# A change to a kernel

A Trainium2 kernel in raw Bass. Each change is traced through the code before it is run; then its result is given, and at the end why.

## The inputs

From the reference program:

~~~python
D_MODEL = 1024
BATCH = 1
SEQ = 256
DEPTH = 1
GLA_HEADS = 4
GLA_DK = 64
GLA_DV = 128
GLA_RANK = 16
GLA_TAU = 16.0
GLA_CHUNK = 64
MOBA_HEADS = 8
MOBA_HD = 64
MOBA_BLOCK = 256
MOBA_TOPK = 3
MOBA_QCHUNK = 64
ROPE_THETA = 10000.0
MIX_WIDTH = GLA_HEADS * GLA_DV + MOBA_HEADS * MOBA_HD
IN_SPLITS = (GLA_HEADS * GLA_DK, GLA_HEADS * GLA_DK, GLA_HEADS * GLA_DV, GLA_HEADS * GLA_DV,
             GLA_RANK, MOBA_HEADS * MOBA_HD, MOBA_HEADS * MOBA_HD, MOBA_HEADS * MOBA_HD)
IN_WIDTH = sum(IN_SPLITS)
PEER_HEADS = 8
PEER_NKEYS = 128
PEER_N = PEER_NKEYS * PEER_NKEYS
PEER_QDIM = 256
PEER_TOPK = 16
PEER_TOKCHUNK = 128
EPS = 1e-6
DEPTH_2 = 2
PLE_DIM = 256
BLOCK = 128
SB_HEADS = 8
SB_DIM = 64
SB_WIDTH = SB_HEADS * SB_DIM
HG_HEADS = 4
HG_DK = 128
HG_DV = 128
HG_QK = HG_HEADS * HG_DK
HG_V = HG_HEADS * HG_DV
HG_CHUNK = 64
AB_SPLITS = [SB_WIDTH] * 3 + [HG_QK] * 2 + [HG_V] * 2
AB_IN = sum(AB_SPLITS)
AB_OUT = SB_WIDTH + HG_V
SW_HEADS = 16
SW_KV_HEADS = 4
def setup_inputs(seed=0):
    out = dict(first_inputs(seed))
    for name, value in second_inputs(seed + 1).items():
        if name != "x":
            out[name + "_2"] = value
    return out
def setup_inputs(seed=0):
    import zlib
    import numpy as np
    out = dict(_drawn_inputs(seed))
    spreads = {}
    factors = {'gla_b_alpha': 2.838,
     'gla_out_norm_w': 4.944,
     'moba_q_norm_w': 8.0,
     'moba_k_norm_w': 8.0,
     'mix_scale': 5.554,
     'norm2_w': 25.589,
     'mix_norm_2': 3.925,
     'hg_out_norm_2': 7.07,
     'q_norm_2': 8.0,
     'k_norm_2': 8.0,
     'sinks_2': 64.0,
     'ffn_norm_2': 3.456,
     'ffn_conv_b_2': 3.612,
     'ple_norm_2': 64.0,
     'rel_bias_2': 4.992}
    for name, (base, spread) in spreads.items():
        noise = np.random.default_rng([zlib.crc32(name.encode()), seed]).standard_normal(out[name].shape)
        drawn = base * np.exp(spread * noise) if base else spread * noise
        out[name] = __import__('jax').numpy.asarray(drawn.astype(out[name].dtype))
    for name, factor in factors.items():
        out[name] = (out[name] * factor).astype(out[name].dtype)
    return out
~~~

## The kernel

This version passes the check below. Parts that the changes do not touch are left out, as marked.

~~~python
from contextlib import ExitStack
import numpy as np
import concourse.bass as bass
from concourse import mybir
F32 = mybir.dt.float32
F32R = mybir.dt.float32r
U32 = mybir.dt.uint32
ALU = mybir.AluOpType
ACT = mybir.ActivationFunctionType
AX = mybir.AxisListType.X
P = 128
D = 1024
S = 256
TT = S // P
KC = D // P
EPS = 1e-6
NEG = -1e30
GH, GDK, GDV, GRANK, CH = 4, 64, 128, 16, 64
HD = 64
# ... lines 20 to 25 left out
BANK = 512
# ... lines 27 to 49 left out
J, N = {}, {}
_at = 0
for _name, _n in PLAN:
    J[_name], N[_name] = _at, _n
# ... lines 54 to 73 left out
def shape_constants():
# ... lines 75 to 89 left out
    half = HD // 2
# ... lines 91 to 117 left out
def build(nc, a, out, at):
    ctx = ExitStack()
    with ctx:
        sems = {}
        def sem(name):
            if name not in sems:
                sems[name] = ctx.enter_context(nc.semaphore(name))
            return sems[name]
        def sb(name, shape, dt=F32):
            return ctx.enter_context(nc.sbuf_tensor(name, shape, dt))
        SLOT, HALF = 4096, 2048
        O_RAW, O_HI, O_LO, O_SCR, O_XN, O_X, O_T, O_PROJ, O_A, O_B, O_END = np.cumsum(
# ... lines 130 to 134 left out
        RAW = place("weights_raw", [P, 2 * SLOT], O_RAW)
# ... lines 136 to 139 left out
        XN = place("x_norm", [P, TT, D], O_XN)
        X = place("x_res", [P, TT, D], O_X)
# ... lines 142 to 148 left out
        HHI = place("hidden_hi", [P, FT, S], O_PROJ, F32R)
        HLO = place("hidden_lo", [P, FT, S], O_SCR, F32R)
# ... lines 151 to 154 left out
        B = place("work_b", [P, 4096], O_B)
        PHI = place("ple_hi", [P, 2, S], O_B + 1024, F32R)
        PLO = place("ple_lo", [P, 2, S], O_B + 1536, F32R)
        C = sb("consts", [P, sum(n for _, n in at.values())])
# ... lines 159 to 164 left out
        SS = sb("stats", [P, 120])
        PS = ctx.enter_context(nc.psum_tensor("ps", [P, 8, BANK], F32))
# ... lines 167 to 169 left out
        ident, cum, suf, incl, ones = (const(n) for n in ("ident", "cum", "suf", "incl", "ones"))
# ... lines 171 to 173 left out
        MIX_COL = {0: 56, 1: None, 2: None}
# ... lines 175 to 177 left out
        PAIRS = (0, 1, 2, 3)
        MIX_PAIRS = {0: PAIRS, 1: PAIRS, 2: PAIRS}
# ... lines 180 to 189 left out
        PT = A[:, 2048:4096].rearrange("p (b t) -> p b t", t=P)
# ... lines 191 to 199 left out
        OUTN = M2[:, 1024:2048].rearrange("p (t n) -> p t n", t=TT)
        SQ = M2[:, 2048:3072].rearrange("p (t n) -> p t n", t=TT)
# ... lines 202 to 218 left out
        VROW = B[0:72, 1200:1328]
# ... lines 220 to 281 left out
        pe_done, evac_done = sem("pe_done"), sem("evac_done")
        raw_loaded = [sem(f"raw_loaded{h}") for h in range(9)]
        hi_ready = [sem(f"hi_ready{h}") for h in range(5)]
        lo_ready = [sem(f"lo_ready{h}") for h in range(5)]
        xn_ready = [sem(f"xn_ready{t}") for t in range(TT)]
        pair_loaded = [sem(f"pair_loaded{n}") for n in range(TOPK)]
        last_v_loaded = [sem(f"last_v_loaded{k}") for k in range(4)]
        def cols512(m, c0, n=512):
# ... lines 290 to 297 left out
        RING = 4
        UP_BODIES = FT // RING
        def halves(n):
            return (2 * n, 2 * n + 1)
# ... lines 302 to 329 left out
        pieces, holder, raw_holder, uses, dmas = {}, [None] * 5, [None] * 9, [0] * 5, [0] * 9
# ... lines 331 to 361 left out
        def split_hi(eng, copy, name, n):
# ... lines 363 to 366 left out
            copy(w.hi[:, :], w.raw[:, :]).then_inc(hi_ready[w.h], 1)
        def split_lo(eng, name, n):
            w = pieces[name, n]
            eng.wait_ge(raw_loaded[w.r], w.landed)
            eng.wait_ge(hi_ready[w.h], w.count)
            eng.tensor_tensor(w.lo[:, :], w.raw[:, :], w.hi[:, :].bitcast(F32), ALU.subtract).then_inc(lo_ready[w.h], 1)
        def window_stats(block, t):
            ss, rs, n = ((8, 56, 8), (104, 72, 8), (40, 48, 4))[block]
# ... lines 375 to 379 left out
        def _(sp):
            def free(name, n):
                b = pieces[name, n].raw_before
                if b is not None:
                    sp.wait_ge(hi_ready[pieces[b].h], pieces[b].count)
                    sp.wait_ge(lo_ready[pieces[b].h], pieces[b].count)
            def load(name, n):
                w = pieces[name, n]
                free(name, n)
                sp.dma_start(part(w.raw, w.src.shape[1]), w.src).then_inc(raw_loaded[w.r], 16)
            sp.dma_start(C[:, 0:P], a["c_small"][:, 0:P]).then_inc(sem("ident_loaded"), 16)
            for t in range(TT):
                sp.dma_start(X[:, t, :], a["x"][0, t * P:(t + 1) * P, :]).then_inc(sem(f"x_loaded{t}"), 16)
# ... lines 393 to 408 left out
            for dst, src in ((LB_GAIN, a["gla_out_norm_w"]), (HG_GAIN, a["hg_out_norm_2"]), (QK_GAIN[0], a["moba_q_norm_w"]),
                             (QK_GAIN[1], a["moba_k_norm_w"]), (QK_GAIN[2], a["q_norm_2"]), (QK_GAIN[3], a["k_norm_2"]),
# ... lines 411 to 416 stand in the diff
                load("wout", p)
            sp.wait_ge(evac_done, END["relb"])
# ... lines 419 to 421 left out
            for p in halves(1):
# ... lines 423 to 430 left out
            sp.wait_ge(pe_done, END["subk_rest"])
            load("query", 5)
# ... lines 433 to 440 stand in the diff
            for p in halves(0):
                load("about", p)
            sp.wait_ge(pe_done, END["hg_L5"])
            sp.wait_ge(sem("h_bexp"), 1)
            for p in halves(1):
                load("about", p)
            def ffn_loads(l):
                def load_up(h, col):
                    src = up_w[l].rearrange("(c p) (g n) -> p c g n", p=P, g=2)
                    dst = RAW[:, h * HALF:(h + 1) * HALF].rearrange("p (c g n) -> p c g n", c=KC, g=2)
                    for g in range(2):
                        sp.dma_start(dst[:, :, g, :], src[:, :, g, bass.ds(col, P)]).then_inc(raw_loaded[h], 16)
# ... lines 453 to 457 left out
                with sp.Fori(1, UP_BODIES) as i:
                    for q in range(RING):
                        w = pieces[f"up{l}", q]
                        sp.wait_ge(hi_ready[w.h], i + (w.count - 1))
                        sp.wait_ge(lo_ready[w.h], i + (w.count - 1))
# ... lines 463 to 487 left out
            for t in range(TT):
                sp.wait_ge(sem("ple_added"), 2 * TT + 2 * t + 2)
                sp.dma_start(out[0, t * P:(t + 1) * P, :], X[:, t, :]).then_inc(sem("out_written"), 16)
# ... lines 491 to 501 stand in the diff
            def chunk_keys(keys, decay, width, part):
                pool.tensor_tensor(keys, part, decay, ALU.mult).then_inc(sem("keys_decayed"), 1)
# ... lines 504 to 506 left out
                    pool.tensor_tensor(KSC[:, c, 0:width], keys[:, c // 2], rows, ALU.mult).then_inc(sem("kst_ready"), 1)
            def gated_gain(gain, gates):
# ... lines 509 to 514 stand in the diff
            pool.wait_ge(sem("gain_loaded"), 16 * 8)
            pool.wait_ge(pe_done, J["conv"] + 1)
            for n in range(2):
# ... lines 518 to 532 left out
            pool.tensor_tensor(XN[:, 0], XN[:, 0], N2W, ALU.mult).then_inc(sem("tokens_scaled"), 1)
            split("query", 2)
            def hold(s, value):
                pool.wait_ge(sem(s), value)
                if not isinstance(value, int):
                    pool.sem_inc(sem("gather_holds"))
# ... lines 539 to 542 left out
            def query_split(n):
                w = pieces["query", n]
                pool.wait_ge(hi_ready[w.h], w.count)
                pool.wait_ge(lo_ready[w.h], w.count)
            def first_pairs():
                pool.wait_ge(sem("idx_ready"), 1)
                last_use = {6: 1, 7: 1, 10: 2, 12: 3, 4: 4, 5: 4, 8: 5, 11: 6, 13: 6, 9: 7, 14: 7}
                for n in (0, 1, 2, 3, 6, 7, 10, 12, 4, 5, 8, 11, 13, 9, 14, 15):
# ... lines 551 to 557 left out
                    elif n in last_use:
                        pool.wait_ge(*pieces["query", last_use[n]].used)
# ... lines 560 to 575 left out
            pool.wait_ge(sem("rows_summed"), 4 * UNITS - 4)
            for n in range(12, 16):
                gather(pair_buf[n][:, 0:D], a["peer_u"][0], 1, n, pair_loaded[n])
# ... lines 579 to 587 stand in the diff
            pool.wait_ge(sem("h_silu"), 2)
            gated_gain(HG_GAIN, proj_ab[:, :, 3072:3584])
            for l in range(2):
                for n in range(2, RING):
                    split(f"up{l}", n)
                def hidden(i, tiles):
                    for q in range(tiles):
                        pool.wait_ge(sem("silu_done"), i * RING + (FT * l + q + 1))
                        g, u = CT[:, q, 0:S], CT[:, q, S:2 * S]
                        hi = HHI[:, :, :].rearrange("p c t -> p (c t)")[:, bass.ds(i * (RING * S) + q * S, S)]
                        lo = HLO[:, :, :].rearrange("p c t -> p (c t)")[:, bass.ds(i * (RING * S) + q * S, S)]
                        pool.tensor_tensor(hi, g, u, ALU.mult).then_inc(sem("hidden_hi_ready"), 1)
# ... lines 600 to 602 left out
                        pool.tensor_tensor(lo, g, hi.bitcast(F32), ALU.subtract).then_inc(sem("hidden_ready"), 1)
# ... lines 604 to 620 left out
        def _(act):
# ... lines 622 to 627 left out
            def root(dst, src, n):
                root_no[0] += 1
                act.wait_ge(sem("sumsq_ready"), root_no[0])
                nc.scalar.activation(dst, src, ACT.Sqrt, bias=eps_col, scale=1.0 / n).then_inc(rstd, 1)
            def x_hi(j, col=None, pairs=PAIRS, jobs=(0, 1, 2, 3)):
                for n in jobs:
                    m = pairs[n]
                    act.wait_ge(pe_done, j + n + 1)
                    if col is None:
                        ins = act.copy(XHI[:, 2 * m:2 * m + 2, :], PS[:, (j + n) % 8, :].rearrange("p (c t) -> p c t", c=2))
                    for c in range(0 if col is None else 2):
                        f = 2 * m + c
                        ins = nc.scalar.activation(XHI[:, f, :], PS[:, (j + n) % 8, c * S:(c + 1) * S], ACT.Copy,
                                                   scale=VEC[:, col + f:col + f + 1])
                    ins.then_inc(sem("x_hi_ready"), 1)
# ... lines 643 to 645 left out
            def norm_root(k, t, first, second):
                xn = XN_PLE if k in (4, 7) else XN
                root_of = 2 * norm_no[t] + t + 1
                norm_no[t] += 1
                act.wait_ge(*first)
                nc.scalar.activation(xn[:, t, 0:BANK], X[:, t, 0:BANK], ACT.Square,
                                     accum_out=SS[:, 96 + 2 * t:97 + 2 * t]).then_inc(sem("squares"), 1)
                act.wait_ge(*second)
                nc.scalar.activation(xn[:, t, BANK:D], X[:, t, BANK:D], ACT.Square,
                                     accum_out=SS[:, 97 + 2 * t:98 + 2 * t]).then_inc(sem("squares"), 1)
                act.wait_ge(sem("squares"), 2 * root_of - 1)
                nc.scalar.activation(SS[:, 100 + t:101 + t], SS[:, 96 + 2 * t:97 + 2 * t], ACT.Identity, bias=eps_col,
                                     scale=1.0 / D).then_inc(sem("half_mean"), 1)
                act.wait_ge(sem("squares"), 2 * root_of)
                act.wait_ge(sem("half_mean"), root_of)
                nc.scalar.activation(SS[:, 2 + t:3 + t], SS[:, 97 + 2 * t:98 + 2 * t], ACT.Sqrt, bias=SS[:, 100 + t:101 + t],
                                     scale=1.0 / D).then_inc(sem("norm_root"), 1)
                roots[k, t] = root_of
                if k in LATE:
                    return
                act.wait_ge(sem("norm_rstd"), root_of)
                for m in range(2):
                    cols = slice(m * BANK, (m + 1) * BANK)
                    nc.scalar.activation(xn[:, t, cols], X[:, t, cols], ACT.Copy, scale=SS[:, 2 + t:3 + t]).then_inc(xn_ready[t], 1)
            def added(job):
                return (evac_done, job + 1)
            def norm_hi(k, t, parts=(0, 1)):
                for half in parts:
                    j = J[f"norm{k}_{t}"] + half
                    act.wait_ge(pe_done, j + 1)
                    for c in range(4):
                        f = 4 * half + c
                        col = NORM_COL[k] + f
                        ins = nc.scalar.activation(XHI[:, f, t * P:(t + 1) * P], PS[:, j % 8, c * P:(c + 1) * P], ACT.Copy,
                                                   scale=VEC[:, col:col + 1])
                    ins.then_inc(sem("norm_hi_ready"), 1)
            def split(name, n):
                split_hi(act, act.copy, name, n)
            eps_col = SS[:, 95:96]
            rows = [("norm1_w", 8), ("mix_norm_2", 16), ("ffn_norm_2", 16), ("ple_norm_2", 16), ("mix_scale", 8), ("norm2_w", 8)]
            r = 0
            for name, n in rows:
                act.dma_start(VROW[r:r + n, :], a[name].rearrange("l (c p) -> (l c) p", p=P)).then_inc(sem("vec_loaded"), 16)
# ... lines 689 to 700 stand in the diff
            for p in range(2, 6):
                split("win", p)
# ... lines 703 to 705 left out
            def moba_root(n):
                root(SS[:, 56 + 16 * n:72 + 16 * n], SS[:, 8 + 16 * n:24 + 16 * n], HD)
# ... lines 708 to 721 left out
            act.wait_ge(evac_done, tile_job("win", 4, 1) + 1)
# ... lines 723 to 736 left out
            def weights_out(j, t, u=None):
                for m in range(2 * (t + 1)):
                    act.wait_ge(pe_done, j + m + 1)
                    act.wait_ge(evac_done, j + m)
                    dst = PT[:, 4 * m:4 * m + 4, :] if u is None else window_weights(u, 4 * m, 4)
                    act.copy(dst, PS[:, (j + m) % 8, :].rearrange("p (b t) -> p b t", b=4)).then_inc(evac_done, 1)
            for p in halves(0):
# ... lines 744 to 747 left out
            weights_out(J["mb_P1"], 1)
            def mixed(k, second):
# ... lines 750 to 764 stand in the diff
                norm_hi(k, 0)
                for piece in between:
                    split(*piece)
                norm_root(k, 1, *(added(tile_job(name, n, 1)) for n in range(2)))
                norm_hi(k, 1)
            mixed(0, "wout")
# ... lines 771 to 774 left out
            for m in range(3):
                j = J["subk_rest"] + m
                act.wait_ge(pe_done, j + 1)
                act.copy(SKT[:, 4 * m + 4:4 * m + 8, :], PS[:, j % 8, :].rearrange("p (b t) -> p b t", b=4)).then_inc(evac_done, 1)
            act.wait_ge(sem("head_done"), 2)
            act.copy(HEAD[:, 1], PS[:, J["query_0"] % 8, 0:2 * P]).then_inc(sem("head_copied"), 1)
# ... lines 781 to 789 left out
            def score_cols(m):
# ... lines 791 to 794 left out
                act.copy(SCORE_HEADS[:, t0:TT, 2 * m * P:2 * (m + 1) * P],
                         PS[:, j % 8, 2 * P * t0:].rearrange("p (t n) -> p t n", n=2 * P)).then_inc(evac_done, 1)
# ... lines 797 to 834 left out
            act.wait_ge(lo_ready[pieces["query", 4].h], pieces["query", 4].count)
# ... lines 836 to 859 left out
            norm_root(2, 0, added(J["peer_0"]), added(J["peer_0"] + 1))
            act_unit(UNITS - 2, 0)
            norm_hi(2, 0)
            act_unit(UNITS - 1, 1, last=True)
            split("ab", 1)
            sqrt_table()
# ... lines 866 to 873 stand in the diff
                act.wait_ge(sem("sb_z"), 4 + 2 * n)
                nc.scalar.activation(t, z, ACT.Abs).then_inc(sem("sb_abs"), 1)
# ... lines 876 to 903 left out
            for n in range(3, 6):
                for m in range(2):
# ... lines 906 to 908 left out
                    nc.scalar.activation(hE[n][:, m * BANK:(m + 1) * BANK], PS[:, j % 8, :], ACT.Exp).then_inc(evac_done, 1)
            act.wait_ge(evac_done, END["ab_6b"])
            nc.scalar.activation(hg, hg, ACT.Silu).then_inc(sem("h_silu"), 1)
# ... lines 912 to 928 left out
                def step(i, tiles, more):
                    def silu(q):
                        act.wait_ge(evac_done, i * 2 * RING + (j0 + 2 * q + 2))
                        nc.scalar.activation(CT[:, q, 0:S], CT[:, q, 0:S], ACT.Silu).then_inc(sem("silu_done"), 1)
                    for q in range(tiles):
                        if more is None or i:
                            act.wait_ge(sem("hidden_ready"), i * RING + (FT * l + q + 1 - RING))
                        act.wait_ge(pe_done, i * 2 * RING + (j0 + 2 * q + 2))
                        summed = more is None or i or q >= 2
                        if summed:
                            for o, b in up_parts(j0, q):
                                ins = act.copy(o, b[:, :, S:2 * S])
                            ins.then_inc(sem("low_copied"), 1)
                        if more is None:
                            w = pieces[f"up{l}", q]
                            act.wait_ge(raw_loaded[w.h], i * 32 + (w.landed + 32))
                            act.copy(w.hi[:, :], w.raw[:, :]).then_inc(hi_ready[w.h], 1)
                        else:
                            split(*more[q])
                        if summed:
                            act.wait_ge(sem("up_summed"), i * RING + ((FT - 2) * l + q - 1))
                        for g in range(2):
                            ins = nc.scalar.activation(CT[:, q, g * S:(g + 1) * S], PS[:, (j0 + 2 * q + g) % 8, 0:S], ACT.Identity,
                                                       bias=CONV[:, l, bass.ds(i * RING + (3 * 2 * FT + g * FT + q), 1)],
                                                       scale=CONV[:, l, bass.ds(i * RING + (2 * 2 * FT + g * FT + q), 1)])
                        ins.then_inc(sem("tap2_done"), 1)
                        if q:
                            silu(q - 1)
                    silu(tiles - 1)
# ... lines 958 to 969 left out
                act.wait_ge(sem("norm_rstd"), roots[4 + 3 * l, t])
# ... lines 971 to 1049 left out
        def _(v):
            own, counts = [0], {}
            def step(ins, s=None, wait=True):
                s = s or "dve_chain"
                counts[s] = counts.get(s, 0) + 1
                ins.then_inc(sem(s), 1)
                if wait:
                    v.wait_ge(sem(s), counts[s])
            def bank(j):
                v.wait_ge(pe_done, j + 1)
                return PS[:, j % 8, :]
            def freed(ins, j, wait=False):
                ins.then_inc(evac_done, 1)
                if wait:
                    v.wait_ge(evac_done, j + 1)
            def bc(ap, n, axis=2):
                x = ap.unsqueeze(axis)
                shape = list(x.shape)
                shape[axis] = n
                return x.broadcast_to(shape)
            norm_no = [0]
            def reciprocal_root(dst, src):
                norm_no[0] += 1
                v.wait_ge(sem("root_done"), norm_no[0])
                step(nc.vector.reciprocal(dst, src))
# ... lines 1075 to 1109 left out
            def norm_rstd(t):
                rstd_no[0] += 1
                v.wait_ge(sem("norm_root"), rstd_no[0])
                nc.vector.reciprocal(SS[:, 2 + t:3 + t], SS[:, 2 + t:3 + t]).then_inc(sem("norm_rstd"), 1)
            def norm_lo(k, t, parts=(0, 1)):
                v.wait_ge(evac_done, J[f"norm{k}_{t}"])
                for half in parts:
                    j = J[f"norm{k}_{t}"] + half
                    src = bank(j)
                    norm_hi_no[0] += 1
                    v.wait_ge(sem("norm_hi_ready"), norm_hi_no[0])
                    for c in range(4):
                        f = 4 * half + c
                        col = NORM_COL[k] + f
                        ins = nc.vector.scalar_tensor_tensor(out=XLO[:, f, t * P:(t + 1) * P], in0=src[:, c * P:(c + 1) * P],
                                                             scalar=VEC[:, col:col + 1],
                                                             in1=XHI[:, f, t * P:(t + 1) * P].bitcast(F32),
                                                             op0=ALU.mult, op1=ALU.subtract)
                    freed(ins, j)
# ... lines 1129 to 1146 left out
            def residual_norm(k, name, behind=None, last=None):
# ... lines 1148 to 1151 left out
                norm_lo(k, 0)
                if behind:
                    split_lo(v, *behind)
                residual(tile_job(name, 1, 1), 1, 1)
                norm_rstd(1)
                if last:
# ... lines 1158 to 1169 stand in the diff
                                    ALU.subtract).then_inc(sem("gr_lo_ready"), 1)
            def early_tables():
                freed(nc.vector.tensor_copy(GRT, bank(J["gr"])[0:GRANK, 0:S]), J["gr"])
                freed(nc.vector.tensor_copy(CONV[:, :, :], bank(J["conv"])[:, 0:8 * 2 * FT].rearrange("p (l n) -> p l n", l=2)),
                      J["conv"])
                v.wait_ge(sem("rel_loaded"), 48)
                freed(nc.vector.tensor_tensor(BROW, bank(J["relb"])[0:SWH, 0:384], OUTSIDE, ALU.add), J["relb"], wait=True)
                v.wait_ge(sem("const_loaded"), 16)
                v.wait_ge(sem("gain_loaded"), 16 * 8)
            half = HD // 2
            def head_norms(view, n, ss, rs, gain, rope=None, ready=None, waiting=None, between=None):
# ... lines 1181 to 1188 left out
                for t in range(TT):
# ... lines 1190 to 1203 left out
                    step(nc.vector.tensor_tensor(x1, x1c, x2s, ALU.subtract), wait=False)
# ... lines 1205 to 1212 left out
            def gla_gate():
# ... lines 1214 to 1217 left out
                freed(ins, J["alpha"], wait=True)
# ... lines 1219 to 1223 left out
            def gla_sums():
                freed(nc.vector.tensor_copy(gB_, bank(J["gla_cum"])), J["gla_cum"])
                freed(nc.vector.tensor_copy(gS, bank(J["gla_cum"] + 1)), J["gla_cum"] + 1)
                freed(nc.vector.tensor_copy(gDECR, bank(J["gla_dec"])[:, 0:8]), J["gla_dec"], wait=True)
            def queries_splits():
                for p in halves(3):
                    split_lo(v, "win", p)
# ... lines 1231 to 1248 stand in the diff
                att_no[0] += 1
                per = BANK // cols
                st = ATT(u)
                v.wait_ge(evac_done, j)
                for m in range(8 // per):
                    src = bank(j + m).rearrange("p (h s) -> p h s", h=per)
                    d = PB[u % 2][:, m * BANK:(m + 1) * BANK].rearrange("p (h s) -> p h s", h=per)
# ... lines 1256 to 1336 left out
            first = PS[:, J["score_first"] % 8, :]
# ... lines 1338 to 1462 left out
            v.sem_inc(sem("rows_summed"))
# ... lines 1464 to 1482 left out
            norm_lo(2, 0)
            vec_unit(UNITS - 1, 1, finish=False, start=False)
            v.wait_ge(sem("weights_ready"), 4 * UNITS)
            for k in range(4):
                v.wait_ge(last_v_loaded[k], 16)
                step(nc.vector.scalar_tensor_tensor(out=X[:, 1, :], in0=pair_buf[12 + k][:, D:2 * D], scalar=r_wt[:, 1, k:k + 1],
# ... lines 1489 to 1496 stand in the diff
            def h_abs():
                step(nc.vector.scalar_tensor_tensor(out=hLN, in0=hf, scalar=-1.0, in1=hf, op0=ALU.mult, op1=ALU.max), "h_abs")
            def h_log_f():
                v.wait_ge(sem("h_log"), 2)
                step(nc.vector.scalar_tensor_tensor(out=hf, in0=hf, scalar=0.0, in1=hLN, op0=ALU.min, op1=ALU.subtract), "h_logf")
# ... lines 1502 to 1504 left out
            def relative(n):
                L, bt, e, _, _ = level(n)
                ref = bt[:, :, L - 1:L].broadcast_to([P, 4 * S // (2 * L), 2 * L])
                step(nc.vector.tensor_tensor(e, bt, ref, ALU.subtract), "h_rel")
            def operands(n):
                L, _, e, qv, kv = level(n)
# ... lines 1511 to 1526 left out
            def sb_logits():
                at_add = at["before_add"][0]
                for m in range(6):
                    j = J["sb_Z"] + m
                    heads, cols = (2, S) if m < 4 else (4, P)
                    add = bc(C[:, at_add:at_add + cols], heads, 1)
                    z, src = (x.rearrange("p (h t) -> p h t", h=heads) for x in (A[:, m * BANK:(m + 1) * BANK], bank(j)))
                    freed(nc.vector.scalar_tensor_tensor(out=z, in0=src, scalar=HD ** -0.5, in1=add, op0=ALU.mult, op1=ALU.add), j, True)
                    v.sem_inc(sem("sb_z"))
# ... lines 1536 to 1590 left out
            operands(5)
            mask_level(4)
            mask_level(5)
# ... lines 1594 to 1602 stand in the diff
                norm_lo(k, 1)
                j0 = J[f"up{l}"]
                def conv(i, tiles, more):
                    for q in range(tiles):
# ... lines 1607 to 1611 left out
                        if more is None:
                            w = pieces[f"up{l}", (q - 1) % RING]
                            v.wait_ge(hi_ready[w.h], i + (w.count + (1 if q else 0)))
                            nc.vector.tensor_tensor(w.lo[:, :], w.raw[:, :], w.hi[:, :].bitcast(F32),
                                                    ALU.subtract).then_inc(lo_ready[w.h], 1)
# ... lines 1617 to 1671 left out
                    v.wait_ge(sem("norm_rstd"), rstd_no[0])
            vec_ffn(0, 3, "about")
            vec_ple(0, 4)
            def window_norm(block, t, ready=None, between=None):
# ... lines 1676 to 1678 left out
                ss, rs = window_stats(block, t)
                step(nc.vector.tensor_tensor(sq, x, x, ALU.mult))
                step(nc.vector.tensor_reduce(ss, sq, AX, ALU.add), "sumsq_ready")
# ... lines 1682 to 1712 left out
            first = att_no[0]
# ... lines 1714 to 1743 left out
        def _(pe):
            def bank(j):
                if j >= 8:
                    pe.wait_ge(evac_done, j - 7)
                return PS[:, j % 8, :]
            def spin(j, n, cols=S):
                b = bank(j)
                for _ in range(n):
                    pe.matmul(b[:, 0:cols], ident, C[:, 0:cols], start=True, stop=True)
            def transposes(j, blocks):
                b = bank(j)
                for n, src in enumerate(blocks):
                    ins = pe.transpose(b[:, n * P:(n + 1) * P], src, ident)
                ins.then_inc(pe_done, 1)
            def mixed_T(k, attended, recurrences):
                if k:
                    pe.wait_ge(evac_done, attended)
# ... lines 1761 to 1767 stand in the diff
                    transposes(J[f"mix{k}"] + n, [XN[:, t, (2 * m + c) * P:(2 * m + c + 1) * P] for c in range(2) for t in range(TT)])
            xn_no = [0, 0]
            def norm_T(k, t):
                xn = X if k in LATE else XN
                for half in range(2):
                    if k == 0:
                        pe.wait_ge(sem(f"x_loaded{t}"), 16)
                    elif k == 5:
                        pe.wait_ge(sem("ple_added"), 2 * t + half + 1)
                    elif k in LATE:
                        pe.wait_ge(evac_done, J[{2: "peer", 4: "down0", 7: "down1"}[k] + f"_{t}"] + half + 1)
                    else:
                        xn_no[t] += 1
                        pe.wait_ge(xn_ready[t], xn_no[t])
                    transposes(J[f"norm{k}_{t}"] + half, [xn[:, t, (4 * half + c) * P:(4 * half + c + 1) * P] for c in range(4)])
# ... lines 1783 to 1790 left out
                return bass.AP(x.tensor, x.offset, [list(x.ap[0]), [O_B + 2048 - O_T, 2], [1, S]])
            def split_weights(name, n, c):
# ... lines 1793 to 1799 stand in the diff
                    if half and between:
                        between()
                    if x_ready[half] is not None:
# ... lines 1803 to 1808 stand in the diff
                    ins.then_inc(pe_done, 1)
            def normed(k, t):
                return J[f"norm{k}_{t}"] + 1, J[f"norm{k}_{t}"] + 2
            def dense_chunk(name, n):
                for t in range(TT):
                    dense_tile(name, n, t)
            def residual_dense(name, k, ready, behind=None, between=None, behind_norm=None, idle=0):
# ... lines 1816 to 1825 left out
                norm_T(k, 0)
                dense_tile(name, 1, 1)
                if behind:
                    behind()
                spin(J[f"norm{k}_1"], idle)
                norm_T(k, 1)
# ... lines 1832 to 1844 stand in the diff
            for c in range(KC):
                ins = product(b[0:GRANK, 0:S], (gr_hi[:, c, :], gr_lo[:, c, :]), xs(c, slice(0, S)), c == 0, c == KC - 1)
            ins.then_inc(pe_done, 1)
            pe.wait_ge(sem("conv_loaded"), 16 * 6)
            for n in range(4):
                ins = pe.transpose(bank(J["conv"])[:, n * 4 * FT:(n + 1) * 4 * FT], CROW[n][:, :], ident[0:4 * FT, 0:4 * FT])
# ... lines 1851 to 1853 left out
            dense_tile("win", 1, 0)
# ... lines 1855 to 1859 left out
            dense_tile("win", 1, 1)
# ... lines 1861 to 1876 left out
            def updates(j, count, kcols, values):
                for c in range(3):
                    pe.wait_ge(sem("kst_ready"), 3 * count + c + 1)
# ... lines 1880 to 1883 left out
            def outputs(j, count, values, queries):
                pe.wait_ge(sem("state_ready"), count + 1)
# ... lines 1886 to 1931 left out
            dense_tile("win", 5, 0)
# ... lines 1933 to 1936 left out
            dense_tile("win", 5, 1)
# ... lines 1938 to 1960 left out
            def head_tokens(t, j):
                hi, lo = split_weights("query", 0, KC)
# ... lines 1963 to 1985 left out
            def queries(m):
                hi, lo = split_weights("query", m, KC)
# ... lines 1988 to 2026 left out
            for t in range(TT):
# ... lines 2028 to 2037 left out
                if t:
                    norm_T(2, 0)
                    sum_rows(UNITS - 2, t)
                    sum_rows(UNITS - 1, t, True)
                for acc in accs:
                    pe.matmul(acc[:, 0:P], zeros, ident, start=False, stop=True, skip_group_check=True).then_inc(pe_done, 1)
# ... lines 2044 to 2052 stand in the diff
            dense_tile("ab", 2, 0)
            pe.wait_ge(evac_done, END["ab_1"])
            qk_T(J["sb_T"], columns(proj_ab, 0, 8))
            dense_tile("ab", 2, 1)
# ... lines 2057 to 2071 left out
            dense_tile("ab", 5, 0)
# ... lines 2073 to 2081 left out
            dense_tile("ab", 5, 1)
            dense_tile("ab", 6, 0)
# ... lines 2084 to 2098 left out
            dense_tile("ab", 6, 1)
# ... lines 2100 to 2154 left out
            def up_tokens(l, p, t):
                hi, lo = split_weights(f"up{l}", p, KC)
# ... lines 2157 to 2171 left out
            def ffn(l, k, ple):
                j0 = J[f"up{l}"]
                def up_tiles(i, tiles, first=0, inside=None):
                    for q in range(first, tiles):
                        w = pieces[f"up{l}", q]
                        pe.wait_ge(lo_ready[w.h], i + w.count)
                        hi, lo = (part(t, KC).rearrange("p c (g n) -> p c g n", g=2) for t in (w.hi, w.lo))
# ... lines 2179 to 2199 left out
                def down_tile(n, t):
                    pe.wait_ge(sem("hidden_ready"), FT * l + 2 * n + 2)
                    hi, lo = split_weights(f"down{l}", n, 2)
# ... lines 2203 to 2223 left out
            def ple(l, k):
# ... lines 2225 to 2229 left out
                def proj(t):
                    hi, lo = split_weights(f"proj{l}", 0, 2)
# ... lines 2232 to 2318 left out
~~~

## The check

Each version is built for the chip and then run in the instruction-level simulator with its race detector on. The run must end, and the outputs must be finite and agree with the reference within bounds. A version can fail by a data race, a semaphore race, a deadlock, NaN or inf, wrong values, a read of memory that it has not written, or a refusal by the build. The simulator fills memory that was never written with NaN and refuses most reads of bytes that still belong to an earlier tile.

## Change 1, to the kernel above

~~~diff
--- before.py
+++ after.py
@@ -411,6 +411,7 @@
                              (ALB[:, :], a["gla_b_alpha"]), (SINK[:, :], a["sinks_2"])):
                 sp.dma_start(dst, src[0].partition_broadcast(P)).then_inc(sem("gain_loaded"), 16)
             sp.dma_start(SCR[:, 3328:4096], a["c_levels"][:, 0:6 * P]).then_inc(sem("levels_loaded"), 16)
+            sp.wait_ge(sem("win_low_half"), 2)
             for p in range(4, 12):
                 load("win", p)
             for p in halves(0):
@@ -433,8 +434,10 @@
             sp.wait_ge(sem("rows_summed"), 4 * UNITS - 3)
             for p in halves(0):
                 load("ab", p)
-            sp.wait_ge(last_v_loaded[3], 16)
+            sp.wait_ge(last_v_loaded[0], 16)
             for p in range(2, 14):
+                if p == 5:
+                    sp.wait_ge(sem("ab_low_half"), 1)
                 load("ab", p)
             sp.wait_ge(sem("h_logf"), 1)
             sp.dma_start(SCR[:, 2048:2048 + 3 * P], a["c_levels"][:, 6 * P:9 * P]).then_inc(sem("spans_loaded"), 16)
@@ -491,11 +494,11 @@
             sp.wait_ge(sem("out_written"), 16 * TT)
         @block.gpsimd
         def _(pool):
-            def split(name, n):
+            def split(name, n, first=0):
                 w = pieces[name, n]
                 pool.wait_ge(raw_loaded[w.r], w.landed)
                 pool.wait_ge(hi_ready[w.h], w.count)
-                for c0 in range(0, HALF, BANK):
+                for c0 in range(first, HALF, BANK):
                     c = slice(c0, c0 + BANK)
                     ins = pool.tensor_tensor(w.lo[:, c], w.raw[:, c], w.hi[:, c].bitcast(F32), ALU.subtract)
                 ins.then_inc(lo_ready[w.h], 1)
@@ -509,6 +512,14 @@
                 for t in range(TT):
                     g4 = gates[:, t].rearrange("p (h n) -> p h n", n=GDV)
                     pool.tensor_tensor(g4, g4, gain.unsqueeze(1).broadcast_to([P, 4, GDV]), ALU.mult).then_inc(sem("gates_gained"), 1)
+            for p in halves(0):
+                w = pieces["win", p]
+                pool.wait_ge(raw_loaded[w.r], w.landed)
+                pool.wait_ge(hi_ready[w.h], w.count)
+                for c0 in range(HALF // 2, HALF, BANK):
+                    c = slice(c0, c0 + BANK)
+                    ins = pool.tensor_tensor(w.lo[:, c], w.raw[:, c], w.hi[:, c].bitcast(F32), ALU.subtract)
+                ins.then_inc(sem("win_low_half"), 1)
             for p in halves(1):
                 split("win", p)
             pool.wait_ge(sem("const_loaded"), 16)
@@ -579,9 +590,10 @@
             for n in range(12, 16):
                 gather(pair_buf[n][:, D:2 * D], a["peer_v"][0], 1, n, last_v_loaded[n - 12])
             split("ab", 0)
+            split("ab", 1, HALF // 2)
             pool.wait_ge(sem("rows_summed"), 4 * UNITS - 1)
             pool.wait_ge(sem("rows_added"), 4)
-            for p in (2, 3, 5, 7, 9, 11, 13):
+            for p in (2, 5, 7, 9, 11, 13):
                 split("ab", p)
             pool.wait_ge(sem("h_sufexp"), 1)
             chunk_keys(hKST, hSF, 512, hKK)
@@ -689,12 +701,13 @@
                 r += n
             act.wait_ge(sem("eps_ready"), 1)
             sqrt_table()
-            for t in range(TT):
-                norm_root(0, t, (sem(f"x_loaded{t}"), 16), (sem(f"x_loaded{t}"), 16))
+            norm_root(0, 0, (sem("x_loaded0"), 16), (sem("x_loaded0"), 16))
+            split("win", 0)
             act.wait_ge(evac_done, END["vecs"])
-            for half in range(2):
-                norm_hi(0, 0, (half,))
-                split("win", half)
+            norm_hi(0, 0, (0,))
+            split("win", 1)
+            norm_hi(0, 0, (1,))
+            norm_root(0, 1, (sem("x_loaded1"), 16), (sem("x_loaded1"), 16))
             norm_hi(0, 1)
             act.wait_ge(sem("gr_loaded"), 32)
             act.copy(W_GR_HI[:, :], SCR[:, 2048:2048 + KC * GRANK]).then_inc(sem("gr_hi_ready"), 1)
@@ -750,15 +763,16 @@
                 sqrt_table()
                 if k == 0:
                     root(SS[:, 16:24], SS[:, 8:16], GDV)
-                x_hi(J[f"mix{k}"], MIX_COL[k], MIX_PAIRS[k], (0, 1))
-                if k:
-                    root(SS[:, 16:24], SS[:, 8:16], GDV)
-                    for p in halves(1):
-                        split(second, p)
-                x_hi(J[f"mix{k}"], MIX_COL[k], MIX_PAIRS[k], (2, 3))
-                if not k:
-                    for p in halves(1):
-                        split(second, p)
+                for t in range(TT if k else 0):
+                    j = J["hg_O"] + t
+                    act.wait_ge(pe_done, j + 1)
+                    nc.scalar.activation(SQ[:, t], PS[:, j % 8, :], ACT.Square).then_inc(sem("head_squares"), 1)
+                    if t:
+                        x_hi(J[f"mix{k}"], MIX_COL[k], MIX_PAIRS[k], (0, 1))
+                    root(SS[:, 16 + 4 * t:20 + 4 * t], SS[:, 8 + 4 * t:12 + 4 * t], GDV)
+                x_hi(J[f"mix{k}"], MIX_COL[k], MIX_PAIRS[k], (2, 3) if k else PAIRS)
+                for p in halves(1):
+                    split(second, p)
             def residual_norm(k, name, between):
                 sqrt_table()
                 norm_root(k, 0, *(added(tile_job(name, n, 0)) for n in range(2)))
@@ -866,8 +880,9 @@
             act.wait_ge(sem("rows_summed"), 4 * UNITS - 1)
             split("ab", 2)
             norm_hi(2, 1)
+            split("ab", 3)
             norm_root(2, 1, added(J["peer_1"]), added(J["peer_1"] + 1))
-            for p in range(3, 10):
+            for p in range(4, 10):
                 split("ab", p)
             hq, hf, hg = proj_ab[:, :, 1536:2048], proj_ab[:, :, 2048:2560], proj_ab[:, :, 3072:3584]
             for n, (z, t) in enumerate(((ZL0, L0), (Z1, L1))):
@@ -1158,12 +1173,16 @@
                     split_lo(v, *last)
             step(nc.vector.memset(SS[:, 95:96], EPS), "eps_ready")
             freed(nc.vector.tensor_copy(VEC[:, :], bank(J["vecs"])[:, 0:72]), J["vecs"], wait=True)
-            for t in range(TT):
-                norm_rstd(t)
+            norm_rstd(0)
+            low = slice(0, HALF // 2)
+            for half in range(2):
+                w = pieces["win", half]
+                v.wait_ge(raw_loaded[w.r], w.landed)
+                v.wait_ge(hi_ready[w.h], w.count)
+                nc.vector.tensor_tensor(w.lo[:, low], w.raw[:, low], w.hi[:, low].bitcast(F32), ALU.subtract).then_inc(lo_ready[w.h], 1)
+                norm_lo(0, 0, (half,))
+            norm_rstd(1)
             v.wait_ge(sem("norm_rstd"), rstd_no[0])
-            for half in range(2):
-                norm_lo(0, 0, (half,))
-                split_lo(v, "win", half)
             norm_lo(0, 1)
             v.wait_ge(sem("gr_hi_ready"), 1)
             nc.vector.tensor_tensor(W_GR_LO[:, :], SCR[:, 2048:2048 + KC * GRANK], W_GR_HI[:, :].bitcast(F32),
@@ -1231,18 +1250,26 @@
             def moba_queries():
                 gla_log_gate()
                 moba_qk(0, waiting=queries_splits)
-            def head_norm(first_job, gates, dst, between=None):
+            def head_norm(first_job, gates, dst):
                 for t in range(TT):
                     freed(nc.vector.tensor_copy(OUTN[:, t], bank(first_job + t)), first_job + t, True)
                     step(nc.vector.tensor_tensor(SQ[:, t], OUTN[:, t], OUTN[:, t], ALU.mult), wait=(t == 1))
-                    if between and t == 0:
-                        between()
                 step(nc.vector.tensor_reduce(SS[:, 8:16], SQ.rearrange("p t (h n) -> p (t h) n", n=GDV), AX, ALU.add), "sumsq_ready")
                 step(nc.vector.tensor_tensor(OUTN, OUTN, gates, ALU.mult))
                 reciprocal_root(SS[:, 16:24], SS[:, 16:24])
                 for t in range(TT):
                     o4, d4 = (x[:, t].rearrange("p (h n) -> p h n", n=GDV) for x in (OUTN, dst))
                     step(nc.vector.tensor_tensor(d4, o4, bc(SS[:, 16 + 4 * t:20 + 4 * t], GDV), ALU.mult), "mixed", t == 1)
+            def hgrn_norm():
+                for t in range(TT):
+                    j, ss, rs = J["hg_O"] + t, SS[:, 8 + 4 * t:12 + 4 * t], SS[:, 16 + 4 * t:20 + 4 * t]
+                    step(nc.vector.tensor_tensor(OUTN[:, t], bank(j), hg[:, t], ALU.mult))
+                    v.wait_ge(sem("head_squares"), t + 1)
+                    v.sem_inc(evac_done)
+                    step(nc.vector.tensor_reduce(ss, SQ[:, t].rearrange("p (h n) -> p h n", n=GDV), AX, ALU.add), "sumsq_ready")
+                    reciprocal_root(rs, rs)
+                    o4, d4 = (x.rearrange("p (h n) -> p h n", n=GDV) for x in (OUTN[:, t], XN[:, t, 512:1024]))
+                    step(nc.vector.tensor_tensor(d4, o4, bc(rs, GDV), ALU.mult), "mixed", t == 1)
             att_no = [0]
             def logits(j, t, add, sink=None):
                 u, cols = att_no[0], (t + 1) * P
@@ -1489,8 +1516,12 @@
                                                     in1=X[:, 1, :], op0=ALU.mult, op1=ALU.add), "rows_added")
             for m in range(2):
                 residual(J["peer_1"] + m, 1, m)
-            split_lo(v, "ab", 1)
+            w = pieces["ab", 1]
+            v.wait_ge(hi_ready[w.h], w.count)
+            low = slice(0, HALF // 2)
+            nc.vector.tensor_tensor(w.lo[:, low], w.raw[:, low], w.hi[:, low].bitcast(F32), ALU.subtract).then_inc(sem("ab_low_half"), 1)
             norm_lo(2, 1)
+            split_lo(v, "ab", 3)
             norm_rstd(1)
             v.wait_ge(sem("norm_rstd"), rstd_no[0])
             hq, hf, hi, hg = (proj_ab[:, :, 1536 + 512 * n:2048 + 512 * n] for n in range(4))
@@ -1594,9 +1625,9 @@
             v.sem_inc(sem("state_ready"))
             split_lo(v, "about", 0)
             v.wait_ge(sem("gates_gained"), 2 * TT)
-            head_norm(J["hg_O"], hg, XN[:, :, 512:1024], lambda: split_lo(v, "about", 1))
+            hgrn_norm()
             x_lo(J["mix1"])
-            for p in halves(1):
+            for p in range(1, 4):
                 split_lo(v, "about", p)
             def vec_ffn(l, k, name):
                 residual_norm(k, name, (f"up{l}", 0), (f"up{l}", 1))
@@ -1761,7 +1792,7 @@
                 for n, m in enumerate(MIX_PAIRS[k]):
                     if n == (2 if k else 0) and recurrences:
                         if k:
-                            spin(J[f"mix{k}"] + n, 9)
+                            spin(J[f"mix{k}"] + n, 4)
                         pe.wait_ge(sem("mixed"), TT * recurrences)
                     if k == 0 and n == 2:
                         pe.wait_ge(evac_done, attended)
@@ -1793,7 +1824,7 @@
                 w = pieces[name, n]
                 pe.wait_ge(lo_ready[w.h], w.count)
                 return part(w.hi, c), part(w.lo, c)
-            def dense_tile(name, n, t, x_ready=(None, None), between=None, parts=(0, 1)):
+            def dense_tile(name, n, t, x_ready=(None, None), between=None, parts=(0, 1), low_half=None):
                 j = tile_job(name, n, t)
                 b = bank(j) if 0 in parts else PS[:, j % 8, :]
                 for half in parts:
@@ -1803,6 +1834,8 @@
                         pe.wait_ge(evac_done, x_ready[half])
                     hi, lo = split_weights(name, 2 * n + half, 4)
                     for c in range(4):
+                        if low_half and c == 2:
+                            pe.wait_ge(low_half, half + 1)
                         f = 4 * half + c
                         ins = product(b, xs(f, slice(t * P, (t + 1) * P)), (hi[:, c, :], lo[:, c, :]), f == 0, f == KC - 1)
                 if 1 in parts:
@@ -1832,13 +1865,16 @@
                 if behind_norm:
                     behind_norm()
             pe.wait_ge(sem("ident_loaded"), 16)
+            for t in range(TT):
+                pe.wait_ge(sem(f"x_loaded{t}"), 16)
+                for c in range(KC):
+                    b = PS[:, J[f"norm0_{t}"] + c // 4, :]
+                    pe.transpose(b[:, c % 4 * P:(c % 4 + 1) * P], X[:, t, c * P:(c + 1) * P], ident)
             pe.wait_ge(sem("vec_loaded"), 16 * 6)
-            pe.transpose(PS[:, J["vecs"], 0:72], VROW[0:72, :], ident[0:72, 0:72]).then_inc(pe_done, 1)
+            pe.transpose(PS[:, J["vecs"], 0:72], VROW[0:72, :], ident[0:72, 0:72]).then_inc(pe_done, 1 + 2 * TT)
+            spin(J["win"], 14, P)
             for t in range(TT):
-                norm_T(0, t)
-            spin(J["win"], 8, P)
-            for t in range(TT):
-                dense_tile("win", 0, t, normed(0, t))
+                dense_tile("win", 0, t, normed(0, t), low_half=sem("win_low_half"))
             b = bank(J["gr"])
             pe.wait_ge(sem("gr_lo_ready"), 1)
             gr_hi, gr_lo = (x[:, :].rearrange("p (c n) -> p c n", c=KC) for x in (W_GR_HI, W_GR_LO))
@@ -2044,9 +2080,10 @@
             j = tile_job("ab", 0, 0)
             spin(j, 8)
             dense_tile("ab", 0, 0, normed(2, 0), parts=(0,))
-            for _ in range(8):
+            for _ in range(6):
                 pe.matmul(PS[:, j % 8, 0:S], zeros, C[:, 0:S], start=False, stop=False, skip_group_check=True)
             norm_T(2, 1)
+            pe.wait_ge(sem("ab_low_half"), 1)
             dense_tile("ab", 0, 0, normed(2, 0), parts=(1,))
             dense_tile("ab", 0, 1, normed(2, 1))
             dense_chunk("ab", 1)
~~~

### Trace

1. The hunks, in order.
- SP: waits `win_low_half` 2 before loading `win` 4..11.
- SP: `last_v_loaded[3]` becomes `last_v_loaded[0]`; waits `ab_low_half` 1 before `ab` 5.
- Pool `split` gains `first`.
- Pool: writes `w.lo[:, 1024:2048]` of `win` 0, 1; increments `win_low_half`.
- Pool: writes the upper half of `ab` 1 lo, signalled on `lo_ready`; `ab` 3 leaves Pool.
- ACT start: `norm_root`, `split`, `norm_hi` reordered.
- ACT `mixed`, k=1: Square of banks `hg_O + t` into `SQ[:, t]`, `head_squares`, two roots in place of one.
- ACT: `split("ab", 3)` moves ahead of `norm_root(2, 1)`.
- DVE start: lower halves of `win` 0, 1 lo; `norm_rstd(1)` later.
- DVE: `between` removed; new `hgrn_norm` reads bank `hg_O + t`.
- DVE: lower half of `ab` 1 on `ab_low_half`; `split_lo(v, "ab", 3)`.
- DVE: `hgrn_norm()` called; `about` 1 split moves behind `x_lo`.
- PE: two `spin` counts and the count of zero matmuls before `norm_T(2, 1)`; `low_half` wait in `dense_tile`; transposes of X first with one `pe_done` increment of 5; wait on `ab_low_half`.

2. `win` 0, 1 split by two engines. HALF = 2048, so DVE writes columns 0:1024 and Pool runs c0 = 1024, 1536. `part(w.lo, 4)` has 512 columns per c, so c = 0, 1 are DVE's and c = 2, 3 Pool's. `split_weights` waits `lo_ready` (DVE); at c == 2 PE waits `win_low_half` ≥ half + 1: 1 for piece 0, 2 for piece 1. Pool increments in piece order. Does SP reload raw under Pool's reads? `free` sees only DVE's `lo_ready`, but `sp.wait_ge(sem("win_low_half"), 2)` precedes loads 4..11 and closes it. Pool's operands are SBUF only, the same form as `split`.

3. `ab` 1. Pool writes 1024:2048 and increments `lo_ready` once; DVE writes 0:1024 and increments `ab_low_half`. PE waits both before `parts=(1,)`. DVE dropped the `raw_loaded` wait of `split_lo`; it keeps `hi_ready` at `w.count`, whose producer, ACT's copy, reads `w.raw` (its waits are in lines left out). The raw slot of `ab` 1 is reused by some later piece; the table is left out, and the wait at p == 5 guards it only if that piece is 5 or later. `lo_ready` still gets one increment per piece, `ab` 3 now from DVE.

4. `last_v_loaded[0]`. SP now loads `ab` 2.. once the first of four last gathers has landed, while three may be in flight. Whether those raw slots alias `pair_buf[13..15]` is decided in lines left out; no finding either way.

5. PE start. Sixteen transposes fill banks `norm0_t + c // 4`, then the `vecs` transpose increments `pe_done` by 1 + 2·2 = 5. Before: 1 for `vecs` plus two jobs per `norm_T(0, t)`, also 5. The Trainium skill, "TensorE: Matmul & The Clock Gate", states matmuls complete in program order, so the increment covers all sixteen. Waits for values 1..5 are all met by that single increment. The `x_loaded` waits are kept. `spin(J["win"], 14, P)` reads `C[:, 0:P]`, behind `ident_loaded`.

6. ACT and DVE start, searched for a cycle. ACT: `norm_root(0, 0)`, split 0, `evac_done` ≥ `END["vecs"]`, `norm_hi` half 0, split 1, `norm_hi` half 1, `norm_root(0, 1)`, `norm_hi(0, 1)`. DVE: VEC copy, `norm_rstd(0)`, lo 0, `norm_lo` half 0, lo 1, `norm_lo` half 1, `norm_rstd(1)`, `norm_lo(0, 1)`. Each DVE wait names an ACT instruction in ACT's order; `norm_root` increments come t = 0 then t = 1 as `rstd_no` expects, and `root_of` is 1, then 2. `norm_T(0, ·)` read X with no `xn_ready`, so k = 0 is late and ACT does not wait on `norm_rstd`. No cycle forms.

7. Root counts in `mixed`. For k = 1 ACT calls `root` twice; `hgrn_norm` steps `sumsq_ready` twice and calls `reciprocal_root` twice. All three counters rise by one more than before, together. `mixed` is still incremented TT times. For k = 0 `range(0)` is empty, `x_hi` takes all four jobs after one root, and PE's k = 0 path needs `mixed` at n == 0, supplied by `head_norm` after that root. The counts agree.

8. Order for k = 1. ACT at t = 1 runs Square 1, then `x_hi` jobs 0, 1, then root 1. The `x_hi` needs `pe_done` ≥ `mix1` + 2. PE's jobs n = 0, 1 need `evac_done` at `attended` and `bank(j)`; the wait on `mixed` comes only at n == 2. DVE's `v.sem_inc(evac_done)` for t = 1 needs only Square 1 and root 0, both already issued. So this runs through.

9. Who reads bank `hg_O + t`? ACT:
`act.wait_ge(pe_done, j + 1)` then `activation(SQ[:, t], PS[:, j % 8, :], ACT.Square)`.
DVE: `tensor_tensor(OUTN[:, t], bank(j), hg[:, t], ALU.mult)`, where `bank` is `v.wait_ge(pe_done, j + 1)` and returns `PS[:, j % 8, :]`.
Both cover all 128 partitions and 512 columns of one bank. Does any line order one read after the other? At t = 0 ACT's only wait in `mixed` before the Square is `pe_done`; DVE's last two before its read are `gates_gained` and `pe_done`. `v.wait_ge(sem("head_squares"), t + 1)` stands after DVE's read, and `step` waits on `dve_chain`, which ACT never reads. It protects the `evac_done` increment and the `SQ` reduce, not the bank. At t = 1 ACT passes root 0, which follows DVE's reduce 0, and DVE passes `root_done` for root 0; both then reach bank `hg_O + 1` with no edge between them. The Trainium skill, "PSUM — Partial Sum Buffer", states that two engines on one bank × quadrant collide, a ScalarE read with a VectorE read included, with an error and wrong data for the readers. The passing pair differs: `norm_lo` waits `norm_hi_ready` before its read, and the old `head_norm` had DVE as sole reader. The two reads here are unordered for both t, and both are released by the same `pe_done` increment.

10. The rest of `hgrn_norm`. `v.sem_inc(evac_done)` is a sequencer increment, but it follows the `dve_chain` wait and the `head_squares` wait, so both readers are complete. The DVE multiply has one PSUM input and one SBUF input, which is legal. ACT's new write of `SQ[:, t]` follows `pe_done` for `hg_O`; earlier users of those `M2` bytes are in lines left out. The arithmetic is unchanged: squares of the raw output, gates times output, scaled by the reciprocal root.

11. `about` 1 is split by DVE after `x_lo(J["mix1"])`; PE's `split_weights` waits `lo_ready` for it, and `mixed_T` needs no weights. Order 0, 1, 2, 3 is kept. The shortened spins add zeros or overwrite with `start=True` and carry no increments.

12. Weighing. The weight splits close on `win_low_half` and `ab_low_half`; counts and orders agree. The missing order in step 9 is present on every schedule and rests on printed lines: ScalarE and VectorE read the same PSUM bank unordered. Steps 3, 4 and 10 hold possible races that depend on unseen tables, and those would be of the same class. The doubt is whether the detector treats two reads of a bank as a conflict. The forecast is a data race, a PSUM bank conflict at `hg_O`.

Verdict before the run: it fails with a data race (chance of passing: 30 in 100).

### Result

The version failed with a data race.

~~~text
PsumBankConflict: PSUM bank conflict (core 0): Activation READ(ps) and the earlier DVE READ(ps) both use PSUM bank 3, partitions 0-31, and nothing orders them: the earlier instruction is DVE instruction #1263 and engine Activation is only synchronized with DVE instructions through #1261.
Prior Instruction I-4682 : DVE TensorTensor wait:S[pe_done]>=156 out=[dt.float32@expert_rows_52_set+21504:[[24576, 128], [1, 512]]] in=[dt.float32@ps_set+1536:[[4096, 128], [1, 512]], dt.float32@proj_59_set+3072:[[7168, 128], [1, 512]]] op=AluOpType.mult  update:S[dve_chain]++1
Current Instruction I-2127 : ACT Activation wait:S[pe_done]>=156 out=[dt.float32@expert_rows_52_set+22528:[[24576, 128], [1, 512]]] in=[dt.float32@ps_set+1536:[[4096, 128], [1, 512]], 0, 1, 0] func=ActivationFunctionType.Square  update:S[head_squares]++1
~~~

## Trying a fix

Step 9 found this: prior read I-4682 is the DVE multiply, current read I-2127 the ACT Square, both released by `pe_done` 156 on bank 3 (1536 / 512). A repair needs one read ordered first; moving DVE's existing `head_squares` wait ahead of its multiply needs no new semaphore.

~~~diff
--- before.py
+++ after.py
@@ -1264,6 +1264,6 @@
                 for t in range(TT):
                     j, ss, rs = J["hg_O"] + t, SS[:, 8 + 4 * t:12 + 4 * t], SS[:, 16 + 4 * t:20 + 4 * t]
+                    v.wait_ge(sem("head_squares"), t + 1)
                     step(nc.vector.tensor_tensor(OUTN[:, t], bank(j), hg[:, t], ALU.mult))
-                    v.wait_ge(sem("head_squares"), t + 1)
                     v.sem_inc(evac_done)
                     step(nc.vector.tensor_reduce(ss, SQ[:, t].rearrange("p (h n) -> p h n", n=GDV), AX, ALU.add), "sumsq_ready")
~~~

The Square's completion now precedes the DVE read for both t, and `step` still completes the multiply before `v.sem_inc(evac_done)`. No count changes. ACT's second Square needs root 0 and so DVE's first reduce, which follows only the first `head_squares` count, so no cycle forms. What remains is a hidden fault behind this one: earlier users of the `SQ` bytes, or the moved `about` 1 split. Most of the change runs before this point, which favours a pass. Chance of passing: 84 in 100.

The patched version passed the check.

The pass confirms that with `v.wait_ge(sem("head_squares"), t + 1)` ahead of the multiply the two reads are ordered, with no cycle. The patch cures the fault; it gives up only the overlap of the Square and the multiply on one bank, and keeps the rest of the change. The moved `about` 1 split and the earlier users of `SQ` were tested only together with it, and the patched version was not run on a chip.

## Why change 1 failed

The rule that decides is that accesses of one bank × quadrant by two engines must be ordered, reads against reads included; the Trainium skill, "PSUM — Partial Sum Buffer", gives it. Before the change, `head_norm` had DVE as the printed sole reader of these banks.

The chip has the same hazard: that page reports `PSUM_COLLISION`, status 1004, and mostly wrong data for colliding readers when the two overlap (not run for this kernel).

The trace in hindsight. Step 9 decided it, with its finding that the `head_squares` wait "stands after DVE's read". Step 6 is too broad in saying that each DVE wait names an ACT instruction: DVE's waits on `raw_loaded` name a DMA, and its `bank` waits name PE; its finding of no cycle stands. The result settles the doubt of step 12: the detector does treat two reads of a bank as a conflict. Steps 3, 4 and 10 rested on left-out lines (the raw slot table, `pair_buf` aliasing, earlier users of `SQ`); the patched version keeps that code and passes, so the simulator finds no such race there. The failing run stopped at t = 0, so it did not show the unordered pair at t = 1; the patched version orders that pair too.

To carry over. When a change lets a second engine access a PSUM bank in the same 32-partition quadrant, be it a read or a write, check that a wait on one access's completion, direct or through other engines, stands before the other access. A shared wait on `pe_done` alone, or a wait placed only after the second access, leaves the pair unordered.
